# A change to a kernel

A Trainium2 kernel in Tile. Each change is traced through the code before it is run; then its result is given, and at the end why.

## The inputs

From the reference program:

~~~python
D_MODEL = 1024
BATCH = 1
SEQ = 512
DEPTH = 1
PLE_DIM = 256
ML_HEADS = 4
ML_DQK = 128
ML_DV = 256
ML_CONV = 4
ML_CHUNK = 64
SW_Q_HEADS = 16
SW_KV_HEADS = 4
SW_HEAD_DIM = 64
SW_WINDOW = 128
D_FF = 4 * D_MODEL
EPS = 1e-6
ML_QK_W = ML_HEADS * ML_DQK
ML_V_W = ML_HEADS * ML_DV
SW_Q_W = SW_Q_HEADS * SW_HEAD_DIM
SW_KV_W = SW_KV_HEADS * SW_HEAD_DIM
SPLIT_SIZES = (2 * ML_QK_W, ML_V_W, ML_V_W, 2 * ML_HEADS, SW_Q_W, SW_KV_W, SW_KV_W, D_MODEL, D_MODEL)
N_IN = sum(SPLIT_SIZES)
kernel_name = "hybrid_mlstm_swa_sink_parallel_block"
_drawn_inputs = setup_inputs
def setup_inputs(seed: int = 0) -> dict:
    key = jax.random.key(seed)
    ks = jax.random.split(key, 20)
    f32 = jnp.float32
    nrm = lambda k, shape, s: jax.random.normal(k, shape, f32) * s
    gain = lambda k, shape: 1.0 + 0.05 * jax.random.normal(k, shape, f32)
    b_if = jnp.concatenate([
        0.1 * jax.random.normal(ks[3], (DEPTH, ML_HEADS), f32),
        3.0 + 0.5 * jax.random.normal(ks[4], (DEPTH, ML_HEADS), f32),
    ], axis=-1)
    return {
        "x": jax.random.normal(ks[0], (BATCH, SEQ, D_MODEL), f32),
        "p": jax.random.normal(ks[1], (DEPTH, BATCH, SEQ, PLE_DIM), f32),
        "norm_mix_g": gain(ks[2], (DEPTH, D_MODEL)),
        "w_in": nrm(ks[5], (DEPTH, D_MODEL, N_IN), D_MODEL ** -0.5),
        "conv_qk": nrm(ks[6], (DEPTH, ML_CONV, 2 * ML_QK_W), ML_CONV ** -0.5),
        "b_if": b_if,
        "mlstm_norm_g": gain(ks[7], (DEPTH, ML_V_W)),
        "sinks": nrm(ks[8], (DEPTH, SW_Q_HEADS), 0.5),
        "w_branch_a": nrm(ks[9], (DEPTH, ML_V_W, D_MODEL), ML_V_W ** -0.5),
        "w_branch_b": nrm(ks[10], (DEPTH, SW_Q_W, D_MODEL), SW_Q_W ** -0.5),
        "w_out": nrm(ks[11], (DEPTH, D_MODEL, D_MODEL), D_MODEL ** -0.5),
        "norm_mlp_g": gain(ks[12], (DEPTH, D_MODEL)),
        "w_up": nrm(ks[13], (DEPTH, D_MODEL, D_FF), D_MODEL ** -0.5),
        "w_down": nrm(ks[14], (DEPTH, D_FF, D_MODEL), D_FF ** -0.5),
        "norm_ple_g": gain(ks[15], (DEPTH, D_MODEL)),
        "w_ple_gate": nrm(ks[16], (DEPTH, D_MODEL, D_MODEL), D_MODEL ** -0.5),
        "w_ple_proj": nrm(ks[17], (DEPTH, PLE_DIM, D_MODEL), PLE_DIM ** -0.5),
        "final_norm_g": gain(ks[18], (D_MODEL,)),
    }
def setup_inputs(seed=0):
    import zlib
    import numpy as np
    out = dict(_drawn_inputs(seed))
    spreads = {}
    factors = {'mlstm_norm_g': 3.946, 'sinks': 24.968, 'norm_ple_g': 26.211}
    for name, (base, spread) in spreads.items():
        noise = np.random.default_rng([zlib.crc32(name.encode()), seed]).standard_normal(out[name].shape)
        drawn = base * np.exp(spread * noise) if base else spread * noise
        out[name] = __import__('jax').numpy.asarray(drawn.astype(out[name].dtype))
    for name, factor in factors.items():
        out[name] = (out[name] * factor).astype(out[name].dtype)
    return out
~~~

## The kernel

This version passes the check below.

~~~python
from contextlib import ExitStack
import numpy as np
import concourse.bass as bass
import concourse.tile as tile
from concourse import mybir
from concourse._compat import with_exitstack
from concourse.masks import make_identity
F32 = mybir.dt.float32
F32R = mybir.dt.float32r
AF = mybir.ActivationFunctionType
ALU = mybir.AluOpType
AX = mybir.AxisListType
P = 128
S = 512
D = 1024
NT = S // P
KT = D // P
EPS = 1e-6
NEG = -1e30
NH = 4
DV = 256
DFF = 4096
PLE = 256
NACT = 34
WB = 4
WRB = 4
LOOK = 2
LMB = 4
@with_exitstack
def block_kernel(
    ctx: ExitStack,
    tc: tile.TileContext,
    x: bass.AP,
    p: bass.AP,
    w_qkml: bass.AP,
    w_vml: bass.AP,
    w_o: bass.AP,
    w_vsif: bass.AP,
    w_qsw: bass.AP,
    w_ksw: bass.AP,
    w_ga: bass.AP,
    w_gb: bass.AP,
    w_a: bass.AP,
    w_b: bass.AP,
    w_out: bass.AP,
    w_up: bass.AP,
    w_down: bass.AP,
    w_pg: bass.AP,
    w_pp: bass.AP,
    g_mix: bass.AP,
    g_ml: bass.AP,
    g_mlp: bass.AP,
    g_ple: bass.AP,
    g_fin: bass.AP,
    conv: bass.AP,
    b_if: bass.AP,
    sinks: bass.AP,
    out: bass.AP,
):
    nc = tc.nc
    V, A, G, T = nc.vector, nc.scalar, nc.gpsimd, nc.tensor
    def pool(stack, name, **kw):
        return stack.enter_context(tc.tile_pool(name=name, bufs=1, reuse_waits="tile", **kw))
    PSUM = bass.MemoryType.PSUM
    st_s, st_a, st_p = ctx.enter_context(ExitStack()), ctx.enter_context(ExitStack()), ctx.enter_context(ExitStack())
    cp = pool(ctx, "cp")
    wp = pool(ctx, "wp")
    bp = pool(ctx, "bp")
    ap = pool(st_a, "ap")
    c1 = pool(st_s, "c1", side="right")
    sp = pool(st_s, "sp", side="right")
    pp = pool(st_p, "pp", space=PSUM)
    n_names = [0]
    def nm(s):
        n_names[0] += 1
        return f"{s}_{n_names[0]}"
    def ps_g():
        return pp.tile([P, 512], F32, tag="g", bufs=2, name=nm("psg"))
    def ps_t():
        return pp.tile([P, 512], F32, tag="t", bufs=2, name=nm("pst"))
    def ps_a():
        return pp.tile([P, 1024], F32, tag="a", bufs=2, name=nm("psa"))
    def four_a():
        a0, a1 = ps_a(), ps_a()
        return [a0[:, :512], a0[:, 512:], a1[:, :512], a1[:, 512:]]
    def act_f(n="f"):
        return ap.tile([P, 512], F32, tag="act", bufs=NACT, name=nm(n))
    def act_r(n="r"):
        return ap.tile([P, 512], F32R, tag="act", bufs=NACT, name=nm(n))
    def act_hl(n="s"):
        return [act_r(n), act_r(n)]
    def big_hl(n):
        hl = [bp.tile([P, KT, 512], F32R, tag="big", bufs=2, name=nm(n)) for _ in range(2)]
        return hl, [[t[:, k, :] for t in hl] for k in range(KT)]
    def tk(n):
        return sp.tile([P, NH * (DV + 1)], F32, tag="tk", bufs=4, name=nm(n))
    def tok_scratch(n="lm"):
        return sp.tile([P, D], F32, tag="lm", bufs=LMB, name=nm(n))
    def small(n, w, bufs=4):
        return cp.tile([P, w], F32, tag=f"{n}{w}", bufs=bufs, name=nm(n))
    def r32(t):
        return t.bitcast(F32)
    def split(dst, src, scale=None):
        if scale is None:
            done = A.copy(dst[0], src)
            V.tensor_sub(dst[1], src, r32(dst[0]))
            return done.ins
        else:
            A.activation(dst[0], src, AF.Copy, scale=scale)
            V.scalar_tensor_tensor(dst[1], src, scale, r32(dst[0]), ALU.mult, ALU.subtract)
    def load_raw(src, n):
        raw = wp.tile([P, 1024], F32, tag="wr", bufs=WRB, name=nm("wr"))
        nc.sync.dma_start(out=raw[:, :n], in_=src)
        return raw
    def load_w(src, n, dims, raw=None):
        if raw is None:
            raw = load_raw(src, n)
        parts = [wp.tile([P, 1024], F32R, tag=t, bufs=WB, name=nm(t))[:, :n] for t in ("wh", "wl")]
        split(parts, raw[:, :n])
        return [q.rearrange("p (k c) -> p k c", k=dims) for q in parts]
    def pairs(a, b):
        return [(a[0], b[0]), (a[0], b[1]), (a[1], b[0])]
    last_mm = [None]
    def chain(ps, ops, first, last, parts=False):
        for i, (l, r) in enumerate(ops):
            last_mm[0] = T.matmul(ps, l, r, start=first and i == 0, stop=last and i == len(ops) - 1, skip_group_check=parts)
    def quads(src, tags):
        t = []
        for i in range(len(tags)):
            if tags[i] == "wr":
                raw = wp.tile([P, 1024], F32, tag="wr", bufs=WRB, name=nm("wr"))[:, :1024]
            else:
                raw = sp.tile([P, 1024], F32, tag=tags[i], bufs=LMB if tags[i] == "lm" else 2, name=nm("wq"))
            nc.sync.dma_start(out=raw, in_=src[i])
            t.append(raw)
        return t
    def mm_T(ps, w, acts, first=True, last=True):
        ops = []
        for k in range(len(acts)):
            ops += pairs([q[:, k, :] for q in w], acts[k])
        chain(ps, ops, first, last)
    def mm_tok(ps, w, acts, m, first=True, last=True):
        ops = []
        for k in range(len(acts)):
            ops += pairs([q[:, m * P : (m + 1) * P] for q in acts[k]], [q[:, k, :] for q in w])
        chain(ps, ops, first, last)
    nc.scalar.preload_act_table_set("sqrt_and_others")
    ident = cp.tile([P, P], F32, name="ident")
    make_identity(nc, ident)
    ones = cp.tile([P, P], F32, name="ones")
    V.memset(ones, 1.0)
    eps_t = cp.tile([P, 1], F32, name="eps_t")
    V.memset(eps_t, EPS)
    zeros4 = c1.tile([4, P], F32, name="zeros4")
    V.memset(zeros4, 0.0)
    band = c1.tile([P, 2 * P], F32, name="band")
    G.memset(band, 0.0)
    G.affine_select(out=band, in_=band, pattern=[[1, 2 * P]], compare_op=ALU.is_gt, fill=NEG, base=0, channel_multiplier=-1)
    G.affine_select(out=band, in_=band, pattern=[[-1, 2 * P]], compare_op=ALU.is_ge, fill=NEG, base=P, channel_multiplier=1)
    tri = c1.tile([P, P], F32, name="tri")
    G.memset(tri, 0.0)
    G.affine_select(out=tri, in_=tri, pattern=[[1, P]], compare_op=ALU.is_ge, fill=NEG, base=0, channel_multiplier=-1)
    def cols(src, n, name, pool=cp):
        t = pool.tile([P, n], F32, name=name)
        nc.sync.dma_start(out=t, in_=src)
        return t
    xt = [tk("xt")[:, :D] for _ in range(NT)]
    def load_x(m, n=1):
        for c in range(n):
            o = slice(c * D // n, (c + 1) * D // n)
            nc.sync.dma_start(out=xt[m][:, o], in_=x[m * P : (m + 1) * P, o])
    grow = tok_scratch("grow")
    V.memset(grow, 0.0)
    nc.sync.dma_start(out=grow[:1, :], in_=g_mix)
    load_x(0, 2)
    vsif = [(0, 3), (3, 3), (6, 2)]
    wv = [load_raw(w_vsif[0, :, k0 * 264 : (k0 + n) * 264], n * 264) for k0, n in vsif]
    load_x(1)
    load_x(2)
    load_x(3)
    bif = c1.tile([P, 8], F32, name="bif")
    nc.sync.dma_start(out=bif, in_=b_if.broadcast_to([P, 8]))
    idle = ps_a()
    def stir(n):
        for i in range(n):
            tc.keep_in_program_order(T.matmul(idle[:, :P], ones, ones, start=True, stop=True))
    stir(9)
    gmix = ps_a()
    for c in range(2):
        T.matmul(gmix[:, c * 512 : (c + 1) * 512], ones, grow[:, c * 512 : (c + 1) * 512], start=True, stop=True)
    stir(4)
    def rstd_of(ss, n):
        w = ss.shape[1]
        sd = small("sd", w)
        A.activation(sd, ss, AF.Sqrt, bias=eps_t, scale=1.0 / n)
        rs = small("rs", w, 5)
        V.reciprocal(rs, sd)
        return rs
    xns = []
    def norm(m):
        xn = tok_scratch("xn")
        ss = small("ss", 1)
        A.activation(xn, xt[m], AF.Square, accum_out=ss)
        rs = rstd_of(ss, D)
        for c in range(2):
            o = slice(c * 512, (c + 1) * 512)
            V.scalar_tensor_tensor(xn[:, o], xt[m][:, o], rs, gmix[:, o], ALU.mult, ALU.mult)
        xns.append(xn)
    vs = []
    gt = c1.tile([P, NT, 8], F32, name="gt")
    h2, hT = big_hl("h")
    hf = []
    def turn(m):
        wide = ps_a() if m == NT - 1 else None
        for kq in range(2):
            ps = wide[:, kq * 512 : (kq + 1) * 512] if wide is not None else ps_t()
            for k in range(4):
                T.transpose(ps[:, k * P : (k + 1) * P], xns[m][:, kq * 512 + k * P : kq * 512 + (k + 1) * P], ident)
            done = split(
                [t[:, 4 * kq : 4 * kq + 4, m * P : (m + 1) * P] for t in h2],
                ps.rearrange("p (k c) -> p k c", k=4),
            )
        return done
    def values(m):
        ps = ps_g()
        for (k0, n), w in zip(vsif, wv):
            mm_tok(ps[:, :264], w, hT[k0 : k0 + n], m, first=k0 == 0, last=k0 == 6)
        t = sp.tile([P, 256], F32, tag="vs", bufs=4, name=nm("vs"))
        A.copy(t, ps[:, :256])
        vs.append(t)
        return V.tensor_add(gt[:, m, :], ps[:, 256:264], bif)
    norm(0)
    turn(0)
    wv = [load_w(None, n * 264, n, raw) for (_, n), raw in zip(vsif, wv)]
    norm(1)
    values(0)
    norm(2)
    turned = turn(1)
    with tc.issue_after(turned):
        norm(3)
    values(1)
    turn(2)
    turn(3)
    values(2)
    gate_in = values(3)
    def proj_T(wd, i, bank=ps_g):
        ps = bank()
        mm_T(ps, load_w(wd[i], KT * P, KT), hT)
        return ps
    HALF = [slice(0, 64), slice(64, 128)]
    kk, kl = [], []
    for i in range(2):
        ps = proj_T(w_ksw, i, ps_t)
        both = [act_r("kk"), act_r("kk")]
        low = [act_r("kl"), act_r("kl")]
        for ab in range(2):
            s, o = HALF[ab], HALF[1 - ab]
            A.copy(both[ab][s, :], ps[s, :])
            V.tensor_sub(low[ab][s, :], ps[s, :], r32(both[ab][s, :]))
            nc.sync.dma_start(out=r32(both[ab])[o, :], in_=r32(both[ab])[s, :])
            nc.sync.dma_start(out=r32(low[ab])[o, :], in_=r32(low[ab])[s, :])
        kk.append(both)
        kl.append(low)
    gml = cols(g_ml, KT, "gml", c1)
    gmlp = cols(g_mlp, KT, "gmlp")
    gple = cols(g_ple, KT, "gple")
    cw = cols(conv, KT * 4, "cw", c1)
    sink = c1.tile([P, 16], F32, name="sink")
    nc.sync.dma_start(out=sink, in_=sinks.broadcast_to([P, 16]))
    dp = pool(ctx, "dp", space=bass.MemoryType.DRAM)
    god = [dp.tile([P, 2, 512], F32, name=nm("god")) for _ in range(4)]
    obanks = []
    def o_bank(i):
        if i in (0, 1, 6, 7):
            return ps_g()
        if i == 2:
            obanks.extend(four_a())
        return obanks[i - 2]
    def o_proj(i):
        ps = proj_T(w_o, i, lambda: o_bank(i))
        t = act_f("sgo")
        A.activation(t, ps, AF.Sigmoid)
        nc.gpsimd.dma_start(out=god[i // 2][:, i % 2, :], in_=t)
    pgi, pgf = ps_t(), ps_t()
    for m in range(NT):
        T.transpose(pgi[:4, m * P : (m + 1) * P], gt[:, m, :4], ident)
        T.transpose(pgf[:4, m * P : (m + 1) * P], gt[:, m, 4:], ident)
    ig = act_f("ig")[:4, :]
    fg = act_f("fg")[:4, :]
    V.tensor_copy(ig, pgi[:4, :])
    V.tensor_copy(fg, pgf[:4, :])
    lf = act_f("lf")[:4, :]
    V.scalar_tensor_tensor(lf, fg, -1.0, fg, ALU.mult, ALU.max)
    A.activation(lf, lf, AF.Exp, scale=-1.0)
    A.activation(lf, lf, AF.Ln, bias=1.0)
    V.scalar_tensor_tensor(lf, fg, 0.0, lf, ALU.min, ALU.subtract)
    mst = act_f("mst")[:4, :]
    V.tensor_tensor_scan(mst, lf, ig, 0.0, ALU.add, ALU.max)
    fl = act_f("fl")[:4, :]
    for c in range(NT):
        V.tensor_tensor_scan(fl[:, c * P : (c + 1) * P], lf[:, c * P : (c + 1) * P], zeros4, 0.0, ALU.add, ALU.add)
    rr = act_f("rr")[:4, :]
    V.tensor_sub(rr, fl, mst)
    rrd = dp.tile([4, 512], F32, name="rrd")
    nc.gpsimd.dma_start(out=rrd, in_=rr)
    gg = [act_f("gg")[:4, :] for _ in range(NT)]
    for t in range(NT):
        sl = slice(t * P, (t + 1) * P)
        V.tensor_sub(gg[t][:, sl], ig[:, sl], fl[:, sl])
        if t:
            V.tensor_scalar_add(gg[t][:, : t * P], gg[t - 1][:, : t * P], fl[:, t * P - 1 : t * P])
    em = act_f("em")[:4, :]
    A.activation(em, mst, AF.Exp, scale=-1.0)
    o_proj(0)
    o_proj(1)
    def h_part(tok, par):
        o = 0 if tok == 2 else 256
        return [[t[:, 2 * k + par - 1, o : o + 256] for t in h2] for k in range(4)]
    def hf_part(tok, par):
        return [hf[t + (2 if tok == 1 else 0)].rearrange("p (k two) c -> p k two c", two=2)[:, :, par - 1, :] for t in range(2)]
    with tc.issue_after(gate_in.ins):
        for m in range(NT):
            hf.append(tk("hf")[:, :D].rearrange("p (k c) -> p k c", k=KT))
            hi, lo = [r32(t[:, :, m * P : (m + 1) * P]) for t in h2]
            V.tensor_add(hf[m], hi, lo)
    A11, A12, A22 = h_part(1, 1), h_part(1, 2), h_part(2, 2)
    def h_sum(name, a, b, op):
        t = sp.tile([P, 4, 256], F32, tag="pT", bufs=2, name=nm(name))
        halves = [t[:, :, :P], t[:, :, P:]]
        for i in range(2):
            V.tensor_tensor(halves[i], a[i], b[i], op)
        return t, halves
    def h_split(t):
        f = []
        for kh in range(2):
            hl = [q.rearrange("p (k c) -> p k c", k=2) for q in act_hl("hS")]
            split(hl, t[:, 2 * kh : 2 * kh + 2, :])
            f += [[q[:, k, :] for q in hl] for k in range(2)]
        return f
    s1, s1h = h_sum("s1", hf_part(2, 1), hf_part(2, 2), ALU.add)
    s2, s2h = h_sum("s2", s1h, hf_part(1, 1), ALU.subtract)
    S2 = h_split(s2)
    S1 = h_split(s1)
    s4, _ = h_sum("s4", hf_part(1, 2), s2h, ALU.subtract)
    s3, _ = h_sum("s3", hf_part(1, 1), hf_part(2, 1), ALU.subtract)
    S3 = h_split(s3)
    S4 = h_split(s4)
    for i in range(2, 5):
        o_proj(i)
    pgc = ps_t()
    with tc.issue_after(last_mm[0].ins):
        for t in range(NT):
            for s in range(t + 1):
                c = (t * NT + s) * 4
                T.transpose(pgc[:, c : c + 4], gg[t][:, s * P : (s + 1) * P], ident[:4, :4])
            c = (NT * NT + t) * 4
            T.transpose(pgc[:, c : c + 4], em[:, t * P : (t + 1) * P], ident[:4, :4])
    gc = c1.tile([P, NT * NT + NT, 4], F32, name="gc")
    for t in range(NT):
        V.tensor_copy(gc[:, t * NT : t * NT + t + 1, :], pgc[:, t * NT * 4 : (t * NT + t + 1) * 4].rearrange("p (a b) -> p a b", b=4))
    V.tensor_copy(gc[:, NT * NT :, :], pgc[:, NT * NT * 4 : (NT * NT + NT) * 4].rearrange("p (a b) -> p a b", b=4))
    for i in range(5, 8):
        o_proj(i)
    vm = []
    for m in range(NT):
        t = tk("vm").rearrange("p (h d) -> p h d", h=NH)
        G.memset(t[:, :, DV : DV + 1], 1.0)
        vm.append(t)
    def seven(form, prod, X, Y, Z, b, post):
        b11, b12, b21, b22 = b
        n = range(len(b11))
        for i in n:
            prod(X, A11, form(b11[i]), i, True)
        post("p1", X)
        for i in n:
            V.tensor_sub(b12[i], b22[i], b12[i])
            V.tensor_add(b11[i], b12[i], b11[i])
        for i in n:
            prod(X, A12, form(b21[i]), i, False, True)
        post("c11", X)
        for i in n:
            V.tensor_sub(b21[i], b21[i], b11[i])
            prod(Z, S2, form(b11[i]), i, True)
            V.tensor_sub(b11[i], b22[i], b11[i])
        post("t21", Z)
        for i in n:
            prod(Z, S1, form(b11[i]), i, False)
        post("t22", Z)
        for i in n:
            prod(Y, S3, form(b12[i]), i, True)
        post("c22", Y)
        for i in n:
            prod(Z, S4, form(b22[i]), i, False, True)
        post("c12", Z)
        for i in n:
            prod(Y, A22, form(b21[i]), i, False, True)
        post("c21", Y)
    def vml():
        raws = quads(w_vml, ["wr", "wr", "lm", "lm", "wr", "wr", "lm", "lm"])
        a, b = ps_a(), ps_a()
        X, Y, Z = [a[:, :512], a[:, 512:]], [b[:, :512], b[:, 512:]], [ps_g(), ps_g()]
        keep = {}
        def prod(ps, f, w, kh, first, last=False):
            for t in range(2):
                ops = []
                for k in range(2):
                    ops += pairs([h[:, t * P : (t + 1) * P] for h in f[2 * kh + k]], [h[:, k, :] for h in w])
                chain(ps[t], ops, first and kh == 0, last and kh == 1, True)
        def post(what, ps):
            for t in range(2):
                if what[0] == "c":
                    half, nh = int(what[1]), int(what[2]) - 1
                    o = vm[t + (2 if half == 1 else 0)][:, 2 * nh : 2 * nh + 2, :DV]
                    src = ps[t].rearrange("p (h d) -> p h d", h=2)
                if what == "p1":
                    keep["p1", t] = act_f("p1")
                    A.copy(keep["p1", t], ps[t])
                elif what == "c11":
                    A.copy(o, src)
                elif what[0] == "t":
                    keep[what, t] = act_f(what)
                    V.tensor_add(keep[what, t], ps[t], keep["p1", t])
                else:
                    k = keep["p1" if what == "c12" else "t" + what[1:], t]
                    V.tensor_add(o, src, k.rearrange("p (h d) -> p h d", h=2))
        seven(lambda r: load_w(None, 1024, 2, r), prod, X, Y, Z, [raws[2 * i : 2 * i + 2] for i in range(4)], post)
    vml()
    def gate_proj(wd):
        out_d = [None] * 4
        for j in range(2):
            raws = quads(wd[4 * j : 4 * j + 4], ["wr"] * 4 if j == 0 else ["pT"] * 2 + ["wr"] * 2)
            a, b = ps_a(), ps_a()
            two = lambda t: t.rearrange("p (n c) -> p n c", n=2)[:, :, :256]
            X, Y, Z = two(a), two(b), [ps_g()[:, :256], ps_g()[:, :256]]
            keep = {}
            res = [sp.tile([P, 2, 512], F32, tag="lm", bufs=LMB, name=nm("gr")) for _ in range(2)]
            def prod(ps, f, w, _, first, last=False):
                for t in range(2):
                    ops = []
                    for k in range(4):
                        ops += pairs([h[:, k, t * P : (t + 1) * P] for h in w], f[k])
                    chain(ps[:, t, :] if ps is not Z else ps[t], ops, first, last, True)
            def add(o, ps, k):
                if ps is Z:
                    for t in range(2):
                        V.tensor_add(o[:, t, :], ps[t], k[:, t, :])
                else:
                    V.tensor_add(o, ps, k)
            def post(what, ps):
                new = lambda: act_f(what).rearrange("p (n c) -> p n c", n=2)
                if what == "p1":
                    keep["p1"] = new()
                    A.copy(keep["p1"], ps)
                elif what[0] == "t":
                    keep[what] = new()
                    add(keep[what], ps, keep["p1"])
                else:
                    half, nh = int(what[1]), int(what[2]) - 1
                    o = res[nh][:, :, 256:] if half == 1 else res[nh][:, :, :256]
                    if what != "c11":
                        k = keep["p1" if what == "c12" else "t" + what[1:]]
                        add(k, ps, k)
                        ps = k
                    A.activation(o, ps, AF.Sigmoid)
            seven(lambda r: load_w(None, 1024, 4, r), prod, X, Y, Z, [raws[i : i + 1] for i in range(4)], post)
            for nh in range(2):
                d = dp.tile([P, 2, 512], F32, name=nm("gd"))
                nc.gpsimd.dma_start(out=d, in_=res[nh])
                out_d[2 * nh + j] = d
        return out_d
    loaded = {}
    def gate_of(put, i):
        if i % 2 == 0:
            loaded[0] = sp.tile([P, 2, 512], F32, tag="pT", bufs=2, name=nm("gl"))
            nc.sync.dma_start(out=loaded[0], in_=put[i // 2])
        return loaded[0][:, i % 2, :]
    gbd = gate_proj(w_gb)
    gad = gate_proj(w_ga)
    qs = {}
    def q_proj(i):
        ps = proj_T(w_qsw, i)
        for ab in range(2):
            s, o = HALF[ab], HALF[1 - ab]
            t = act_r("qs")
            A.copy(t[s, :], ps[s, :])
            V.tensor_sub(t[o, :], ps[s, :], r32(t[s, :]))
            qs[i, ab] = t
    for i in range(4):
        q_proj(i)
    qk = [None] * 8
    def qk_proj(i):
        ps = proj_T(w_qkml, i)
        acc = act_f("acc")
        A.activation(acc, ps, AF.Copy, scale=cw[:, i * 4 + 3 : i * 4 + 4])
        for s in range(1, 4):
            V.scalar_tensor_tensor(
                acc[:, s:], ps[:, : S - s], cw[:, i * 4 + 3 - s : i * 4 + 4 - s], acc[:, s:], ALU.mult, ALU.add
            )
        qk[i] = acc
    def silu(i):
        sg = act_f("sg")
        A.activation(sg, qk[i], AF.Sigmoid)
        V.scalar_tensor_tensor(qk[i], qk[i], P**-0.5 if i < 4 else 1.0, sg, ALU.mult, ALU.mult)
    yb = [None] * 8
    units = [(kp, n, ab) for kp in range(2) for n in range(NT) for ab in range(2)]
    probs = {}
    def swa_probs(kp, n, ab):
        k0 = max(n - 1, 0) * P
        ls = ps_a()
        for g in range(4):
            q = qs[kp * 4 + g, ab]
            o = ls[:, g * 256 : (g + 1) * 256]
            T.matmul(o, q[:, n * P : (n + 1) * P], kk[kp][ab][:, k0 : k0 + 256], start=True, stop=False)
            T.matmul(o, q[:, n * P : (n + 1) * P], kl[kp][ab][:, k0 : k0 + 256], start=False, stop=True)
        W = P if n == 0 else 2 * P
        kv = 2 * kp + ab
        sk = sink[:, kv * 4 : kv * 4 + 4]
        lm3 = tok_scratch().rearrange("p (g k) -> p g k", g=4)[:, :, :W]
        mx = small("mx", 4)
        for g in range(4):
            V.tensor_tensor_reduce(
                lm3[:, g, :], ls[:, g * 256 : g * 256 + W], band[:, 256 - W :], 0.125, sk[:, g : g + 1], ALU.add, ALU.max, mx[:, g : g + 1]
            )
        nmx = small("nmx", 4)
        V.tensor_scalar_mul(nmx, mx, -1.0)
        ds = small("ds", 4)
        V.tensor_sub(ds, sk, mx)
        es = small("es", 4)
        A.activation(es, ds, AF.Exp)
        sm = small("sm", 4)
        for g in range(4):
            A.activation(lm3[:, g, :], lm3[:, g, :], AF.Exp, bias=nmx[:, g : g + 1], accum_out=sm[:, g : g + 1])
        V.tensor_add(sm, sm, es)
        rc = small("rc", 4)
        V.reciprocal(rc, sm)
        V.tensor_tensor(lm3, lm3, rc.unsqueeze(2).broadcast_to([P, 4, W]), ALU.mult)
        probs[kp, n, ab] = lm3
    def swa_out(kp, n):
        nk = 1 if n == 0 else 2
        lm3 = [probs.pop((kp, n, ab)) for ab in range(2)]
        pTs = []
        for j in range(nk):
            pt = ps_a()
            for ab in range(2):
                for g in range(4):
                    c = ab * 512 + g * P
                    T.transpose(pt[:, c : c + P], lm3[ab][:, g, j * P : (j + 1) * P], ident)
            pT = sp.tile([P, 1024], F32, tag="pT", bufs=2, name=nm("pT"))
            A.copy(pT, pt)
            pTs.append(pT)
        o = ps_t()
        for j in range(nk):
            for ab in range(2):
                c = (2 * kp + ab) * 64
                T.matmul(
                    o[HALF[ab], :],
                    vs[n + 1 - nk + j][:, c : c + 64],
                    pTs[j][:, ab * 512 : (ab + 1) * 512],
                    start=j == 0,
                    stop=j == nk - 1,
                )
        for g in range(4):
            if n == 0:
                yb[kp * 4 + g] = act_hl("yb")
            split([t[:, n * P : (n + 1) * P] for t in yb[kp * 4 + g]], o[:, g * P : (g + 1) * P])
    fill = [lambda: qk_proj(0)] + [lambda i=i: q_proj(i) for i in range(4, 8)]
    fill += [lambda i=i: qk_proj(i) for i in (4, 1, 5, 2, 6, 3)]
    for u in range(LOOK):
        swa_probs(*units[u])
    for u in range(16):
        if u % 3 or u < 3:
            fill.pop(0)()
        if u + LOOK < 16:
            swa_probs(*units[u + LOOK])
        if u % 2:
            swa_out(*units[u][:2])
    qk_proj(7)
    for h in range(NH):
        silu(h)
        silu(4 + h)
    hs = [[act_f("hs") for _ in range(2)] for _ in range(NH)]
    hd = c1.tile([P, NH, NT], F32, name="hd")
    hss = c1.tile([P, NH, NT], F32, name="hss")
    wts = {}
    def h_of(h, t):
        return hs[h][t // 2][:, (t % 2) * DV : (t % 2 + 1) * DV]
    def ml_weights(h):
        pr = sp.tile([P, 512], F32, tag="pr", bufs=2, name=nm("pr"))
        nc.sync.dma_start(out=pr, in_=rrd[h : h + 1, :].broadcast_to([P, 512]))
        dg = act_f("dg")
        V.tensor_tensor(
            dg.rearrange("p (t j) -> p t j", t=NT),
            pr.rearrange("p (t j) -> p t j", t=NT),
            tri.unsqueeze(1).broadcast_to([P, NT, P]),
            ALU.add,
        )
        wT = []
        for s in range(NT):
            dm = act_f("dm")
            n0 = s * P
            for t in range(s, NT):
                src = dg if t == s else pr
                A.activation(
                    dm[:, t * P : (t + 1) * P],
                    src[:, t * P : (t + 1) * P],
                    AF.Exp,
                    bias=gc[:, t * NT + s, h : h + 1],
                )
            psc = ps_t()
            T.matmul(psc[:, n0:], qk[4 + h][:, n0 : n0 + P], qk[h][:, n0:], start=True, stop=True)
            V.tensor_mul(dm[:, n0:], psc[:, n0:], dm[:, n0:])
            wT.append(dm)
        wts[h] = wT
    def ml_out(h):
        wT = wts.pop(h)
        for t in range(NT):
            pn = ps_t()
            for s in range(t + 1):
                T.matmul(
                    pn[:, : DV + 1], wT[s][:, t * P : (t + 1) * P], vm[s][:, h, :], start=s == 0, stop=s == t
                )
            A.copy(h_of(h, t), pn[:, :DV])
            V.tensor_copy(hd[:, h, t : t + 1], pn[:, DV : DV + 1])
        den = small("den", NT, 2)
        V.scalar_tensor_tensor(den, hd[:, h, :], -1.0, hd[:, h, :], ALU.mult, ALU.max)
        V.tensor_max(den, den, gc[:, NT * NT :, h])
        rd = small("rd", NT, 3)
        V.reciprocal(rd, den)
        jk = act_f("jk")
        for t in range(NT):
            A.activation(jk[:, :DV], h_of(h, t), AF.Square, scale=rd[:, t : t + 1], accum_out=hss[:, h, t : t + 1])
        return rd
    def ml_norm(heads, rds):
        n = len(heads) * NT
        rs = rstd_of(hss[:, heads[0] : heads[-1] + 1, :].rearrange("p h t -> p (h t)"), DV)
        for j, h in enumerate(heads):
            V.tensor_mul(rs[:, j * NT : (j + 1) * NT], rs[:, j * NT : (j + 1) * NT], rds[j])
            for t in range(NT):
                V.tensor_scalar_mul(h_of(h, t), h_of(h, t), rs[:, j * NT + t : j * NT + t + 1])
    t2 = [None] * 8
    def branch_b(i):
        ps = ps_g()
        mm_T(ps, load_w(w_b[i], KT * P, KT), yb)
        t2[i] = act_f("gb")
        V.tensor_mul(t2[i], ps, gate_of(gbd, i))
    _, ya = big_hl("ya")
    def ya_of(h):
        for i in (2 * h, 2 * h + 1):
            sg = act_f("sy")
            pt = ps_t()
            for t in range(NT):
                T.transpose(pt[:, t * P : (t + 1) * P], h_of(h, t)[:, (i % 2) * P : (i % 2 + 1) * P], ident)
            V.scalar_tensor_tensor(sg, pt, gml[:, i : i + 1], gate_of(god, i), ALU.mult, ALU.mult)
            split(ya[i], sg)
    ml_weights(0)
    rds = []
    for h in range(NH):
        branch_b(2 * h)
        if h + 1 < NH:
            ml_weights(h + 1)
        rds.append(ml_out(h))
        branch_b(2 * h + 1)
        if h == 1:
            ml_norm([0, 1], rds)
        elif h > 1:
            ml_norm([h], rds[h:])
            ya_of(h - 2)
    ya_of(2)
    ya_of(3)
    mg = []
    for i in range(8):
        ps = ps_g()
        mm_T(ps, load_w(w_a[i], KT * P, KT), ya)
        sg = act_f("sga")
        V.tensor_mul(sg, ps, gate_of(gad, i))
        G.tensor_tensor(sg, sg, t2[i], ALU.add)
        m_ = act_hl("mg")
        split(m_, sg)
        mg.append(m_)
    st_s.close()
    st_p.close()
    xp = pool(ctx, "xp", side="right")
    pp = pool(ctx, "pq", space=PSUM)
    XK = xp.tile([P, NT, D], F32, name="xk")
    xk = [XK[:, m, :] for m in range(NT)]
    for m in range(NT):
        nc.sync.dma_start(out=xk[m], in_=x[m * P : (m + 1) * P, :])
    def pair():
        return pp.tile([P, 2, 512], F32, tag="pair", bufs=3, name=nm("psp"))
    def ps_g():
        return pp.tile([P, 512], F32, tag="g", bufs=2, name=nm("psg"))
    def columns_of(dst, k, g):
        ps = pair()[:, 0, :]
        for m in range(NT):
            T.transpose(ps[:, m * P : (m + 1) * P], xk[m][:, k * P : (k + 1) * P], ident)
        split(dst[k], ps, g[:, k : k + 1])
    x1b, x1 = big_hl("x1")
    for nh in range(2):
        if nh == 0:
            a, b = pair(), pair()
            pv = [a[:, 0, :], a[:, 1, :], b[:, 0, :], b[:, 1, :]]
        else:
            a = pair()
            pv = [a[:, 0, :], a[:, 1, :], ps_g(), ps_g()]
        for c in range(4):
            w = load_w(w_out[nh * 4 + c], 2 * 512, 2)
            for m in range(NT):
                mm_tok(pv[m], w, mg[2 * c : 2 * c + 2], m, first=c == 0, last=c == 3)
        for m in range(NT):
            o = xk[m][:, nh * 512 : (nh + 1) * 512]
            V.tensor_add(o, pv[m], o)
        for k in range(4):
            columns_of(x1, 4 * nh + k, gmlp)
    st_a.close()
    st_m, st_n = ExitStack(), ExitStack()
    np_ = pool(st_n, "np")
    mp = pool(st_m, "mp")
    F = lambda: mp.tile([P, 8, 256], F32, tag="F", bufs=1, name=nm("F"))
    A21, A11, A22, A12, S1, S2, S3, S4 = range(8)
    rB = mp.tile([P, 512], F32, name="rB")
    p1 = np_.tile([P, 2, 512], F32, name="p1")
    psr = pair()[:, 0, :]
    for m in range(NT):
        junk = np_.tile([P, 7 * 256], F32, tag="uf", bufs=8, name=nm("junk"))[:, :D]
        ss = small("ss", 1)
        A.activation(junk, xk[m], AF.Square, accum_out=ss)
        dg = mp.tile([P, 512], F32, tag="rt", bufs=3, name=nm("dg"))[:, :P]
        V.tensor_scalar_mul(dg, ident, rstd_of(ss, D))
        T.matmul(psr[:, m * P : (m + 1) * P], ones, dg, start=True, stop=True)
    A.copy(rB, psr)
    def load_down(q):
        raws = []
        for c in range(8):
            if c < 6:
                t = np_.tile([P, 1024], F32, tag="wd", bufs=6, name=nm("wd"))
            else:
                t = wp.tile([P, 1024], F32, tag="wr", bufs=WRB, name=nm("wr"))[:, :1024]
            nc.sync.dma_start(out=t, in_=w_down[q * 8 + c])
            raws.append(t)
        return raws
    def up(q, uf):
        fs = None
        for f in range(8):
            ps = ps_g()
            mm_T(ps, load_w(w_up[q * 8 + f], KT * P, KT), x1)
            a = mp.tile([P, 512], F32, tag="rt", bufs=3, name=nm("rt"))
            V.scalar_tensor_tensor(a, ps, 0.0, rB, ALU.max, ALU.mult)
            if f % 2 == 0:
                fs = F()
            o = 2 * (f % 2)
            A.activation(fs[:, o : o + 2, :].rearrange("p a b -> p (a b)"), a, AF.Square)
            if f % 2:
                hl = [np_.tile([P, 7 * 256], F32R, tag="uf", bufs=8, name=nm("uf")) for _ in range(2)]
                cut = 3 * 256 if f == 7 else 0
                if cut:
                    split([t[:, :cut] for t in hl], fs[:, 1:4, :].rearrange("p a b -> p (a b)"))
                V.tensor_add(fs[:, S1, :], fs[:, A21, :], fs[:, A22, :])
                V.tensor_sub(fs[:, S3, :], fs[:, A11, :], fs[:, A21, :])
                V.tensor_sub(fs[:, S2, :], fs[:, S1, :], fs[:, A11, :])
                V.tensor_sub(fs[:, S4, :], fs[:, A12, :], fs[:, S2, :])
                split([t[:, cut:] for t in hl], fs[:, 1 + cut // 256 :, :].rearrange("p a b -> p (a b)"))
                uf.append(hl)
    def down(q, uf):
        raws = load_down(q)
        b11, b12, b21, b22 = [[raws[4 * kh + i] for kh in range(2)] for i in range(4)]
        X, Y, Z = pair(), pair(), pair()
        def form(raw):
            return load_w(None, 1024, 2, raw)
        def prod(ps, a, w, kh, first, last):
            for t in range(2):
                o = (a - 1) * 256 + t * P
                ops = []
                for k in range(2):
                    ops += pairs([h[:, o : o + P] for h in uf[2 * kh + k]], [h[:, k, :] for h in w])
                chain(ps[:, t, :], ops, first and kh == 0, last and kh == 1, True)
        def acc(ps, toks, n):
            o = XK[:, 2 * toks : 2 * toks + 2, n * 512 : (n + 1) * 512]
            return V.tensor_add(o, ps, o)
        def acc_p1(toks, n):
            if q == 3:
                tc.keep_in_program_order(acc(p1, toks, n))
        for kh in range(2):
            V.tensor_sub(b12[kh], b22[kh], b12[kh])
        for kh in range(2):
            w = form(b11[kh])
            prod(X, A11, w, kh, True, False)
            V.tensor_add(b11[kh], b12[kh], b11[kh])
            w = form(b11[kh])
            prod(Y, S2, w, kh, True, False)
        if q == 0:
            A.copy(p1, X)
        else:
            V.tensor_add(p1, X, p1)
        acc(Y, 1, 1)
        for kh in range(2):
            w = form(b21[kh])
            prod(X, A12, w, kh, False, True)
            V.tensor_sub(b21[kh], b21[kh], b11[kh])
        acc(X, 1, 0)
        for kh in range(2):
            prod(Y, S3, form(b12[kh]), kh, False, False)
        acc(Y, 0, 1)
        acc_p1(0, 1)
        for kh in range(2):
            V.tensor_sub(b11[kh], b22[kh], b11[kh])
            prod(Z, S1, form(b11[kh]), kh, True, False)
        acc(Z, 0, 1)
        acc_p1(1, 1)
        acc_p1(0, 0)
        for kh in range(2):
            prod(Y, A22, form(b21[kh]), kh, False, True)
        acc(Y, 0, 0)
        for kh in range(2):
            prod(Z, S4, form(b22[kh]), kh, False, True)
        acc(Z, 1, 1)
    def ple_rows():
        ep = pool(st_n, "ep")
        pT = [[ep.tile([P, 512], F32R, name=nm("pT")) for _ in range(2)] for _ in range(2)]
        for m in range(NT):
            t = ep.tile([P, PLE], F32, tag="ptok", bufs=4, name=nm("ptok"))
            nc.sync.dma_start(out=t, in_=p[m * P : (m + 1) * P, :])
            ps = ps_g()
            for k in range(2):
                T.transpose(ps[:, k * P : (k + 1) * P], t[:, k * P : (k + 1) * P], ident)
            for k in range(2):
                split([q[:, m * P : (m + 1) * P] for q in pT[k]], ps[:, k * P : (k + 1) * P])
        return pT
    for q in range(4):
        uf = []
        up(q, uf)
        if q == 3:
            st_m.close()
            pT = ple_rows()
        down(q, uf)
    wp0 = load_w(w_pp[0], 2 * 512, 2)
    st_n.close()
    tp = pool(ctx, "tp")
    pe = [tp.tile([P, D], F32, name=nm("pe")) for _ in range(NT)]
    gfin = tp.tile([P, D], F32, name="gfin")
    nc.sync.dma_start(out=gfin, in_=g_fin.broadcast_to([P, D]))
    V.tensor_scalar_mul(gfin, gfin, -(D**0.5) / 8192)
    def ple(nh, w):
        for m in range(NT):
            ps = ps_g()
            mm_tok(ps, w, pT, m)
            evicted = A.copy(pe[m][:, nh * 512 : (nh + 1) * 512], ps)
        return evicted.ins
    x2b, x2 = big_hl("x2")
    for k in range(4):
        columns_of(x2, k, gple)
    ple(0, wp0)
    for k in range(4, 8):
        columns_of(x2, k, gple)
    evicted = ple(1, load_w(w_pp[1], 2 * 512, 2))
    rk = []
    fs = cp.tile([P, NT, 4], F32, name="fs")
    with tc.issue_after(evicted):
        for m in range(NT):
            junk = tp.tile([P, D], F32, tag="junk", bufs=1, name=nm("junk"))
            ss = small("ss", 1)
            A.activation(junk, xk[m], AF.Square, accum_out=ss)
            rk.append(rstd_of(ss, D))
    def tmp(n):
        return tp.tile([P, 512], F32, tag="tmp", bufs=8, name=nm(n))
    def gate(m, c, n, ps):
        sg = tmp("sgp")
        A.activation(sg[:, :n], ps, AF.Sigmoid, scale=rk[m])
        if (m, c) == (NT - 1, D - 256):
            nc.scalar.preload_act_table_set("sqrt_and_others")
        pr = tmp("prod")[:, :n]
        V.tensor_mul(pr, sg[:, :n], pe[m][:, c : c + n])
        part = xk[m][:, c : c + n]
        if m < NT - 1:
            V.tensor_add(part, part, pr)
        else:
            V.scalar_tensor_tensor(part, part, -1.0, pr, ALU.mult, ALU.subtract)
        if c < D - 256:
            A.activation(sg[:, :n], part, AF.Square, accum_out=fs[:, m, c // 256 : c // 256 + 1])
        return part
    def one(n):
        return tp.tile([P, 1], F32, tag=n, bufs=4, name=nm(n))
    def inv_sqrt(ss):
        bits, y, t = one("bits"), one("iy"), one("it")
        I = mybir.dt.int32
        V.tensor_scalar(bits.bitcast(I), ss.bitcast(I), 1, None, ALU.logical_shift_right)
        V.tensor_scalar(y.bitcast(I), bits.bitcast(I), -1.0, float(0x5F3759DF), ALU.mult, ALU.add)
        for three in (3.0, 12.0, 768.0):
            V.tensor_scalar(t, y, y, ss, ALU.mult, ALU.mult)
            V.tensor_scalar(y, t, three, y, ALU.subtract, ALU.mult)
        return y
    def final(m, s, part):
        ss = one("fss")
        V.tensor_tensor_reduce(tmp("sq")[:, :256], part, part, 1.0, s, ALU.mult, ALU.add, ss)
        if m < NT - 1:
            rs = inv_sqrt(ss)
        else:
            sd, rs = one("fsd"), one("frs")
            A.activation(sd, ss, AF.Sqrt, scale=2.0**-26)
            V.reciprocal(rs, sd)
        o = xk[m][:, 512:]
        if m < NT - 1:
            A.activation(zs[m], zs[m], AF.Copy, scale=rs)
            nc.sync.dma_start(out=out[m * P : (m + 1) * P, :512], in_=zs[m])
            V.scalar_tensor_tensor(o, o, rs, gfin[:, 512:], ALU.mult, ALU.mult)
            nc.sync.dma_start(out=out[m * P : (m + 1) * P, 512:], in_=o)
        else:
            V.scalar_tensor_tensor(o, o, rs, gfin[:, 512:], ALU.mult, ALU.mult)
            nc.sync.dma_start(out=out[m * P : (m + 1) * P, 512:], in_=o)
            A.activation(zs[m], zs[m], AF.Copy, scale=rs)
            nc.scalar.dma_start(out=out[m * P : (m + 1) * P, :512], in_=zs[m])
    a, b = pair(), pair()
    pv = [a[:, 0, :], a[:, 1, :], b[:, 0, :], b[:, 1, :]]
    for c in range(4):
        w = load_w(w_pg[c], 2 * 512, 2)
        for m in range(NT):
            mm_tok(pv[m], w, x2[2 * c : 2 * c + 2], m, first=c == 0, last=c == 3)
    zs = []
    for m in range(NT):
        gate(m, 0, 512, pv[m])
        zs.append(tp.tile([P, 512], F32, name=nm("z")))
        V.tensor_mul(zs[m], xk[m][:, :512], gfin[:, :512])
    wg = [load_w(w_pg[4 + c], 2 * 512, 2) for c in range(4)]
    for m in range(NT):
        for o in (0, 256):
            ps = ps_g()[:, :256]
            for c in range(4):
                mm_tok(ps, [q[:, :, o : o + 256] for q in wg[c]], x2[2 * c : 2 * c + 2], m, first=c == 0, last=c == 3)
            part = gate(m, 512 + o, 256, ps)
            if o == 0:
                s = one("fse")
                V.tensor_scalar(s, fs[:, m, :1], fs[:, m, 2:3], D * EPS, ALU.add, ALU.add)
        final(m, s, part)
_ORDER = [
    "x", "p", "w_qkml", "w_vml", "w_o", "w_vsif", "w_qsw", "w_ksw", "w_ga", "w_gb", "w_a", "w_b", "w_out",
    "w_up", "w_down", "w_pg", "w_pp", "g_mix", "g_ml", "g_mlp", "g_ple", "g_fin", "conv", "b_if", "sinks",
]
def _t_form(w, kt=KT):
    k, n = w.shape
    c = k // (kt * P)
    return w.reshape(c, kt, P, n // P, P).transpose(3, 0, 2, 1, 4).reshape(n // P * c, P, kt * P)
def _tok_form(w, kt, width):
    k, n = w.shape
    c = k // (kt * P)
    return w.reshape(c, kt, P, n // width, width).transpose(3, 0, 2, 1, 4).reshape(n // width * c, P, kt * width)
def _halves(w):
    return w.reshape(4, 2, P, 2, 2, 256).transpose(4, 1, 3, 2, 0, 5).reshape(8, P, 1024)
def _quarters(w):
    return w.reshape(2, 2, 2, P, 2, 512).transpose(0, 2, 4, 3, 1, 5).reshape(8, P, 1024)
def _heads(w):
    k = w.shape[0]
    return w.reshape(k, 2, 2, 4, 64).transpose(0, 1, 3, 2, 4).reshape(k, 1024)
def _columns(g):
    return g.reshape(-1, P).T
def _layout(i):
    w = i["w_in"][0]
    down = i["w_down"][0]
    return {
        "x": i["x"][0],
        "p": i["p"][0, 0],
        "w_qkml": _t_form(w[:, 0:1024]),
        "w_vml": _quarters(w[:, 1024:2048]).reshape(2, 4, P, 1024).transpose(1, 0, 2, 3).reshape(8, P, 1024),
        "w_o": _t_form(w[:, 2048:3072]),
        "w_vsif": _tok_form(np.concatenate([w[:, 4360:4616], w[:, 3072:3080]], axis=1), 8, 264),
        "w_qsw": _t_form(_heads(w[:, 3080:4104])),
        "w_ksw": _t_form(w[:, 4104:4360]),
        "w_ga": _halves(w[:, 4616:5640]),
        "w_gb": _halves(w[:, 5640:6664]),
        "w_a": _t_form(i["w_branch_a"][0]),
        "w_b": _t_form(_heads(i["w_branch_b"][0].T).T),
        "w_out": _tok_form(i["w_out"][0], 2, 512),
        "w_up": _t_form(i["w_up"][0]),
        "w_down": np.concatenate([_quarters(down[q * 1024 : (q + 1) * 1024]) for q in range(4)], axis=0),
        "w_pg": _tok_form(i["w_ple_gate"][0], 2, 512),
        "w_pp": _tok_form(i["w_ple_proj"][0], 2, 512),
        "g_mix": i["norm_mix_g"],
        "g_ml": _columns(i["mlstm_norm_g"][0]),
        "g_mlp": _columns(i["norm_mlp_g"][0]),
        "g_ple": _columns(i["norm_ple_g"][0]),
        "g_fin": i["final_norm_g"][None, :],
        "conv": i["conv_qk"][0].reshape(4, KT, P).transpose(2, 1, 0).reshape(P, KT * 4),
        "b_if": i["b_if"],
        "sinks": i["sinks"],
    }
def kernel(**inputs):
    import concourse.bacc as _bacc
    from concourse.bass_utils import run_bass_kernel_spmd as _run
    given = {k: np.asarray(v) for k, v in inputs.items()}
    nc = _bacc.Bacc("TRN2", target_bir_lowering=False, num_devices=1)
    laid = _layout(given)
    arrays, args = {}, []
    for name in _ORDER:
        a = np.ascontiguousarray(laid[name])
        arrays[f"in_{name}"] = a
        args.append(nc.dram_tensor(f"in_{name}", a.shape, mybir.dt.from_np(a.dtype), kind="ExternalInput").ap())
    args.append(nc.dram_tensor("out_0", (S, D), F32, kind="ExternalOutput").ap())
    with tile.TileContext(nc) as tc:
        block_kernel(tc, *args)
    r = _run(nc, [arrays], core_ids=[0])
    return r.results[0]["out_0"].reshape(1, S, D)
~~~

## The check

Each version is built for the chip and then run in the instruction-level simulator with its race detector on. The run must end, and the outputs must be finite and agree with the reference within bounds. A version can fail by a data race, a semaphore race, a deadlock, NaN or inf, wrong values, a read of memory that it has not written, or a refusal by the build. The simulator fills memory that was never written with NaN and refuses most reads of bytes that still belong to an earlier tile. Tile gives a tile its slot at its first write; tiles of one tag take their slots in the order in which the code first writes them, while other ready work may be reordered; a deadlock over slots is found when the kernel is built.

## Change 1, to the kernel above

~~~diff
--- before.py
+++ after.py
@@ -26,6 +26,7 @@
 WRB = 4
 LOOK = 2
 LMB = 4
+LMW = 1088
 @with_exitstack
 def block_kernel(
     ctx: ExitStack,
@@ -95,7 +96,10 @@
     def tk(n):
         return sp.tile([P, NH * (DV + 1)], F32, tag="tk", bufs=4, name=nm(n))
     def tok_scratch(n="lm"):
-        return sp.tile([P, D], F32, tag="lm", bufs=LMB, name=nm(n))
+        return sp.tile([P, LMW], F32, tag="lm", bufs=LMB, name=nm(n))[:, :D]
+    def head_values():
+        t = sp.tile([P, LMW], F32R, tag="lm", bufs=LMB, name=nm("vh"))[:, : NT * (DV + 1)]
+        return t.rearrange("p (s d) -> p s d", s=NT)
     def small(n, w, bufs=4):
         return cp.tile([P, w], F32, tag=f"{n}{w}", bufs=bufs, name=nm(n))
     def r32(t):
@@ -130,7 +134,7 @@
             if tags[i] == "wr":
                 raw = wp.tile([P, 1024], F32, tag="wr", bufs=WRB, name=nm("wr"))[:, :1024]
             else:
-                raw = sp.tile([P, 1024], F32, tag=tags[i], bufs=LMB if tags[i] == "lm" else 2, name=nm("wq"))
+                raw = tok_scratch("wq") if tags[i] == "lm" else sp.tile([P, 1024], F32, tag=tags[i], bufs=2, name=nm("wq"))
             nc.sync.dma_start(out=raw, in_=src[i])
             t.append(raw)
         return t
@@ -433,7 +437,7 @@
             two = lambda t: t.rearrange("p (n c) -> p n c", n=2)[:, :, :256]
             X, Y, Z = two(a), two(b), [ps_g()[:, :256], ps_g()[:, :256]]
             keep = {}
-            res = [sp.tile([P, 2, 512], F32, tag="lm", bufs=LMB, name=nm("gr")) for _ in range(2)]
+            res = [tok_scratch("gr").rearrange("p (n c) -> p n c", n=2) for _ in range(2)]
             def prod(ps, f, w, _, first, last=False):
                 for t in range(2):
                     ops = []
@@ -594,8 +598,15 @@
             tri.unsqueeze(1).broadcast_to([P, NT, P]),
             ALU.add,
         )
-        wT = []
+        if h < 2:
+            room = bp.tile([P, KT, 512], F32R, tag="big", bufs=2, name=nm("wT"))
+            w0, w1, w2, l0, l1 = [room[:, k, :] for k in range(5)]
+        else:
+            w0, w1, w2, l0, l1 = [act_r("wT") for _ in range(5)]
+        wT = [(w0, l0), (w1[:, : 3 * P], l1[:, : 3 * P]), (w2[:, : 2 * P], w2[:, 2 * P :]), (w1[:, 3 * P :], l1[:, 3 * P :])]
+        vhl = [head_values() for _ in range(2)]
         for s in range(NT):
+            split([v[:, s, :] for v in vhl], vm[s][:, h, :])
             dm = act_f("dm")
             n0 = s * P
             for t in range(s, NT):
@@ -609,16 +620,16 @@
             psc = ps_t()
             T.matmul(psc[:, n0:], qk[4 + h][:, n0 : n0 + P], qk[h][:, n0:], start=True, stop=True)
             V.tensor_mul(dm[:, n0:], psc[:, n0:], dm[:, n0:])
-            wT.append(dm)
-        wts[h] = wT
+            split(wT[s], dm[:, n0:])
+        wts[h] = wT, vhl
     def ml_out(h):
-        wT = wts.pop(h)
+        wT, vhl = wts.pop(h)
         for t in range(NT):
             pn = ps_t()
+            ops = []
             for s in range(t + 1):
-                T.matmul(
-                    pn[:, : DV + 1], wT[s][:, t * P : (t + 1) * P], vm[s][:, h, :], start=s == 0, stop=s == t
-                )
+                ops += pairs([w[:, (t - s) * P : (t - s + 1) * P] for w in wT[s]], [v[:, s, :] for v in vhl])
+            chain(pn[:, : DV + 1], ops, True, True)
             A.copy(h_of(h, t), pn[:, :DV])
             V.tensor_copy(hd[:, h, t : t + 1], pn[:, DV : DV + 1])
         den = small("den", NT, 2)
@@ -643,8 +654,10 @@
         mm_T(ps, load_w(w_b[i], KT * P, KT), yb)
         t2[i] = act_f("gb")
         V.tensor_mul(t2[i], ps, gate_of(gbd, i))
-    _, ya = big_hl("ya")
+    ya = []
     def ya_of(h):
+        if not ya:
+            ya.extend(big_hl("ya")[1])
         for i in (2 * h, 2 * h + 1):
             sg = act_f("sy")
             pt = ps_t()
~~~

### Trace

1. Hunks in order.
- `LMW = 1088`: new width of tag "lm".
- `tok_scratch` becomes a [P,1088] tile cut to 1024; `head_values` adds an F32R "lm" tile viewed [P,4,257].
- `quads`: "lm" raws come from `tok_scratch`.
- `gate_proj`: `res` comes from `tok_scratch`, viewed [P,2,512].
- `ml_weights`: five F32R rooms (tag "big" for h<2, tag "act" for h≥2), two `vhl` tiles, `split` of `vm` and of `dm`.
- `ml_out`: F32R matmul triples into `pn[:, :257]`, tag "t".
- `ya`: `big_hl("ya")` moves into the first `ya_of`.

2. Space. "lm" grows from 4096 to 4352 bytes per slot, 4 slots: +1024 bytes per partition. The tags "big" and "act" keep their sizes. The growth is small, so no sum is formed. 4·257 = 1028 ≤ 1088, so the view fits.

3. Packing of `wT`. `dm[:, n0:]` has widths 512, 384, 256, 128 for s = 0..3.
- wT[0] = (w0, l0): 512 each.
- wT[1] = columns 0:384 of w1, l1.
- wT[2] = w2[0:256], w2[256:512].
- wT[3] = columns 384:512 of w1, l1.
Widths match and regions are disjoint. Reads in `ml_out` use `(t-s)*P`. At t=3 the ends are s=1 → 256:384, s=2 → 128:256, s=3 → 0:128, all inside what `split` wrote. Block t of `dm` sits at offset (t−s)·128 from n0, which agrees. `room[:,5:8]` is never read.

4. `vhl` writers. `split` writes all 257 columns for each s from `vm[s][:, h, :]`. Column 256 comes from `G.memset(..., 1.0)`, giving hi 1, lo 0. All four s are written before `ml_out(h)` reads them. ACT writes hi, DVE reads it as `r32`; both are tracked tile accesses.

5. Slots of "lm" (4). Code order: ml_weights(0), branch_b(0), ml_weights(1), ml_out(0), branch_b(1), branch_b(2), ml_weights(2), ml_out(1). `vhl(0)` takes 2 slots, freed by the last `lm3` tiles once `swa_out` has read them. `vhl(1)` takes the other 2. `vhl(2)` needs `vhl(0)` released by ml_out(0), which comes earlier in code. `vhl(3)` needs ml_out(1), also earlier. The peak is 4 of 4 and no cycle forms.

6. Slots of "big" (2). `room(0)` needs a slot of `h2`. The last reader of `hT` is `qk_proj(7)`, which precedes it and depends on nothing later. `room(1)` takes the second slot. `ya_of(0)` is first called at h=2, after ml_out(0) and ml_out(1) have read both rooms, so both `ya` tiles find slots. Heads 2 and 3 use "act", which keeps `ya` out of a cycle.

7. Slots of "act" (34). On entry: `yb` 16 tiles live until branch_b(7), plus `qk` 8, total 24. `hs` tiles and `t2` tiles take slots at first write.
- ml_weights(0): `dg` + one `dm` → 26 peak; frees qk0, qk4 → 22.
- branch_b(0): 23. ml_weights(1): peak 25, then 21. ml_out(0): hs +2 → 23, `jk` passing. branch_b(1): 24.
- h=1: branch_b(2) 25. ml_weights(2): `dg` 26, `dm` 27, w0, l0 29, next `dm` after release, w1, l1 31, w2 32; peak 32. `dg`, `dm`, qk2, qk6 go: 25+5−2 = 28. ml_out(1): 30, `jk` 31. branch_b(3): 31.

8. h=2, the tightest trip. branch_b(4) makes t2[4]: 32 live. These are yb 16, qk3 and qk7 2, wT(2) 5, hs(0) and hs(1) 4, t2[0..4] 5: 16+2+5+4+5 = 32. ml_weights(3) first writes `dg` (33), then `dm` (34), and w0 needs slot 35. Can anything free a slot out of order? Tiles of one tag are first written in code order, so `hs(2)` in ml_out(2) cannot be written before w0 of head 3.

9. What frees without a new "act" first write?
- wT(2) tiles are released when ml_out(2)'s matmuls have read them. Those need `pn = ps_t()`, tag "t", 2 slots, first written in code order. The four `psc` tiles of ml_weights(3) come before the `pn` tiles of ml_out(2).
- `psc` s=0 is released by `V.tensor_mul` into `dm`0. `psc` s=1 takes the other slot, and its release needs `dm`1, an "act" tile ordered after w0 and l0. `psc` s=2 can take the first slot and is stuck likewise. `psc` s=3 has no slot, so no `pn` of ml_out(2) is ever written and wT(2) stays live.
- `dm`0 is released only after `split(wT[0], dm)`, which needs w0. `dg` is read for every s up to 3. qk3 and qk7 are read by `psc` s=3.
- `yb` is held until branch_b(7), whose t2 and "g" slots are ordered later: `ps_g` of branch_b(5) and (6) fill both "g" slots and wait for t2[5], an "act" tile.
- `hs(0)`: `ya_of(0)` transposes into `ps_t()`, ordered after the blocked "t" tiles. t2 is held until the `mg` loop.
No slot is released.

10. Recount against the passing code at the same point, with `dm` kept as wT (4 per head). After ml_weights(0): 24−2+4 = 26. b(0) 27. ml_weights(1) peak 32, then 29. ml_out(0): +2 −4 → 27. b(1), b(2): 29. ml_weights(2): peak 34, then 31. ml_out(1): 29. b(3), b(4): 31. ml_weights(3): `dg` + 4 `dm` would give 36 if nothing frees. That disagrees with NACT = 34 in passing code and needs resolving.

11. Resolution. In the passing code `qk3` and `qk7` are read until `psc` s=3, whose matmul needs a "t" slot only: `psc`0 and `psc`1 free with `dm`0 (33) and `dm`1 (34). Then `psc`2 and `psc`3 are written, qk3 and qk7 are released (32), and `dm`2 and `dm`3 fit at 34. The count 31 on entry is therefore exactly what NACT = 34 allows. In the changed code entry is 32, and only `dm`0 fits. `psc`1 and `psc`2 then hold both "t" slots, so `psc`3 cannot run and the qk pair is not released. Step 9 stands.

12. Operand legality. The moving operand is now F32R with 257 columns, an odd count, at element offsets s·257. Existing F32R matmuls use 256, 264 and 512. The Trainium skill does not say whether an odd float32r width is allowed, so this remains a possible refusal at trace time and is not established by the printed lines.

13. Weighing. The "act" exhaustion in ml_weights(3) is certain on every schedule: w0 of head 3 needs a 35th slot, and every release sits behind later first writes on "act", "t" or "g". It would be found at build as a slot deadlock. The odd-width F32R refusal would be met earlier if such a rule exists, but it is unsupported. Forecast: deadlock over "act" slots.

Verdict before the run: it deadlocks (chance of passing: 5 in 100).

### Result

The version deadlocked.

~~~text
DeadlockException: Deadlock detected!
Tile gl_726_4069 (needed by I-4070, InstDMACopy from kernel.py::479) is waiting for a slot of tag 'pT' of pool 'sp' (bufs=2); all of that tag's slots are held by gl_682_3865, gl_718_4023.
Tile wT_685_3872 (needed by I-3889, InstTensorCopy from kernel.py::109) is waiting for a slot of tag 'act' of pool 'ap' (bufs=34); all of that tag's slots are held by acc_569_3318, acc_579_3389, dg_684_3870, dm_692_3881, gb_613_3508, gb_639_3644, gb_644_3677, gb_674_3817, gb_681_3864, hs_588_3418, hs_589_3419, hs_590_3420, hs_591_3421, wT_648_3685, wT_649_3686, wT_650_3687, wT_651_3688, wT_652_3689, yb_382_2415, yb_383_2416, yb_384_2419, yb_385_2420, yb_386_2423, yb_387_2424, yb_388_2427, yb_389_2428, yb_500_2973, yb_501_2974, yb_502_2977, yb_503_2978, yb_504_2981, yb_505_2982, yb_506_2985, yb [cut]
Tile pst_699_3916 (needed by I-3917, InstMatmult from kernel.py::621) is waiting for a slot of tag 't' of pool 'pp' (bufs=2); all of that tag's slots are held by pst_695_3897, pst_697_3907.
Tile psg_734_4124 (needed by I-4131, InstMatmult from kernel.py::130) is waiting for a slot of tag 'g' of pool 'pp' (bufs=2); all of that tag's slots are held by psg_707_3973, psg_721_4037.
Tile wh_781_4347 (needed by I-4349, InstTensorCopy from kernel.py::109) is waiting for a slot of tag 'wh' of pool 'wp' (bufs=4); all of that tag's slots are held by wh_736_4127, wh_758_4229, wh_766_4269, wh_773_4307.
Tile wr_810_4501 (needed by I-4502, InstDMACopy from kernel.py::117) is waiting for a slot of tag 'wr' of pool 'wp' (bufs=4); all of that tag's slots are held by wr_780_4345, wr_787_4383, wr_795_4423, wr_802_4461.
If the tiles on a line above must be live at the same time, raise bufs= for their tag or give some of them another tag.
  line 1009, in kernel: with tile.TileContext(nc) as tc:
~~~

## Trying a fix

Steps 8 and 9 found it: wT_685 is head 3's w0, refused by all 34 "act" slots, dg_684 and dm_692 among them, while pst_695 and pst_697 hold both "t" slots. The "act" list is cut. Heads 2 and 3 need rooms outside "act".

~~~diff
--- before.py
+++ after.py
@@ -599,9 +599,6 @@
             ALU.add,
         )
-        if h < 2:
-            room = bp.tile([P, KT, 512], F32R, tag="big", bufs=2, name=nm("wT"))
-            w0, w1, w2, l0, l1 = [room[:, k, :] for k in range(5)]
-        else:
-            w0, w1, w2, l0, l1 = [act_r("wT") for _ in range(5)]
+        room = bp.tile([P, KT, 512], F32R, tag="big", bufs=2, name=nm("wT"))
+        w0, w1, w2, l0, l1 = [room[:, k, :] for k in range(5)]
         wT = [(w0, l0), (w1[:, : 3 * P], l1[:, : 3 * P]), (w2[:, : 2 * P], w2[:, 2 * P :]), (w1[:, 3 * P :], l1[:, 3 * P :])]
         vhl = [head_values() for _ in range(2)]
@@ -678,7 +675,6 @@
         elif h > 1:
             ml_norm([h], rds[h:])
-            ya_of(h - 2)
-    ya_of(2)
-    ya_of(3)
+    for h in range(NH):
+        ya_of(h)
     mg = []
     for i in range(8):
~~~

Rooms 2 and 3 reuse "big" after ml_out(0) and ml_out(1), both earlier in code; the ya tiles follow the loop. ml_weights(3) then enters with 27 "act" tiles and peaks at 29. Keeping hs longer gives yb 16, hs 8, t2 8, so 32, and 33 with sg. No tag grows. What remains is the untested 257-column F32R matmul, and the values, which the deadlock kept from being run. Chance of passing: 77 in 100.

The patched version was refused by the build.

~~~text
DOES NOT COMPILE: (Matmult: I-3562)Source Kernel "kernel:"File "kernel.py",line 130 [INTERNAL_ERROR] [NCC_IXCG864] ISA check failed
 6# 0x0000559FC3FAB59B in bin/walrus_driver
[cut]
~~~

### A second try, on top of the first

The first fault is gone: the slot deadlock no longer appears, and one it hid now shows, the risk raised in step 12. The message names Matmult I-3562 at line 130, the matmul in chain, with a failed ISA check. It names no field. Earlier tile numbers, gb_613_3508 and gb_639_3644, bracket ml_out(0), so I-3562 is likely its first matmul. There pn[:, : DV + 1] and v[:, s, :] have 257 columns, and the views start at 257·s; the float32r matmuls of the passing code have even widths. An odd width or start is the likely fault, set off by head_values and the chain call. The repair needs even rows with the extra column written. Padding vm itself to 258 lets its memset and split supply that column as float32r.

~~~diff
--- before.py
+++ after.py
@@ -95,9 +95,9 @@
         return hl, [[t[:, k, :] for t in hl] for k in range(KT)]
     def tk(n):
-        return sp.tile([P, NH * (DV + 1)], F32, tag="tk", bufs=4, name=nm(n))
+        return sp.tile([P, NH * (DV + 2)], F32, tag="tk", bufs=4, name=nm(n))
     def tok_scratch(n="lm"):
         return sp.tile([P, LMW], F32, tag="lm", bufs=LMB, name=nm(n))[:, :D]
     def head_values():
-        t = sp.tile([P, LMW], F32R, tag="lm", bufs=LMB, name=nm("vh"))[:, : NT * (DV + 1)]
+        t = sp.tile([P, LMW], F32R, tag="lm", bufs=LMB, name=nm("vh"))[:, : NT * (DV + 2)]
         return t.rearrange("p (s d) -> p s d", s=NT)
     def small(n, w, bufs=4):
@@ -369,5 +369,5 @@
     for m in range(NT):
         t = tk("vm").rearrange("p (h d) -> p h d", h=NH)
-        G.memset(t[:, :, DV : DV + 1], 1.0)
+        G.memset(t[:, :, DV:], 1.0)
         vm.append(t)
     def seven(form, prod, X, Y, Z, b, post):
@@ -627,5 +627,5 @@
             for s in range(t + 1):
                 ops += pairs([w[:, (t - s) * P : (t - s + 1) * P] for w in wT[s]], [v[:, s, :] for v in vhl])
-            chain(pn[:, : DV + 1], ops, True, True)
+            chain(pn[:, : DV + 2], ops, True, True)
             A.copy(h_of(h, t), pn[:, :DV])
             V.tensor_copy(hd[:, h, t : t + 1], pn[:, DV : DV + 1])
~~~

All float32r rows in ml_out become 258 wide at even starts. NT·258 = 1032 fits LMW = 1088, and pn stays inside 512 columns. The second ones column is written, split and never read out, so no result changes. A "tk" tile grows from 4112 to 4128 bytes, at most 64 bytes over four slots. The message names no field, so another operand rule could be the cause; numerical bounds are also still untested. Chance of passing: 86 in 100.

The patched version passed the check.

The run confirms the even rows: the build accepts them and the values agree; it was not run on a chip. The second try left width or start open, but its own placing of I-3562 settles part of that. Counting tile and instruction numbers on from gb_613_3508 makes I-3562 the first matmul of ml_out(0), with t = 0 and s = 0. Its row starts at column 0, so an odd start cannot be why it was refused, and the odd width of 257 is left. Whether an odd start alone would be refused is not shown. Both faults are cured and the triples kept. Given up is the overlap of the first `ya_of` calls with the head loop. The pad column could instead be written in `head_values`. The first forecast's "peaks at 29" is a floor: four `dm` tiles may overlap, which makes 32.

## Why change 1 failed

The rule that decides the deadlock is stated with the check: tiles of one tag are first written in code order. The original entered `ml_weights(3)` with 31 live tiles, so two `dm` fitted, the `psc` tiles drained and the `qk` pair was freed.

The second fault has a rule of its own. The build's ISA check refused the float32r matmul of `ml_out` whose row was 257 columns wide, and it accepted rows of 258. The refused matmul, I-3562, reads `v[:, 0, :]`, which starts at column 0, so its odd width is the likely ground. The message names no field, so it does not say whether the width of the operand or that of the output is what it forbids. The original was protected because its 257-column matmuls in `ml_out` read plain `F32` tiles, and its float32r ones had even widths.

On a chip. The build stops while the instructions are being ordered, so no program exists and nothing reaches a chip.

The trace in hindsight. Steps 8 and 9 decided the deadlock: the count 16+2+5+4+5 = 32, plus `dg` and `dm`, and the blocked "t" and "g" slots agree with the message. Step 10 recounts the original's entry of 31 correctly.

The peaks in step 7 are floors, because `dm` tiles may overlap; the 32 live tiles of step 8 do not rest on them.

Step 12 rightly kept the 257-column float32r operand open as a risk, but it placed the refusal at trace time, and step 13 expected it to be met earlier than the deadlock. It came later: the refusal showed only in code generation, after the slots had been settled. The patched version has rows of 258, and it passed.

To carry over. When a change adds long-lived tiles to a shared Tile tag, count the live slots at the tightest loop trip against `bufs`. Then check whether each release waits on a later first write of that tag, or of a small PSUM tag blocked behind it. When a matmul's operands turn from float32 to float32r, check the width of its rows too: the build refused 257 here and took 258, and a deadlock can hide such a refusal in a later build stage.
